# A change to a kernel

A Trainium2 kernel in raw Bass. Each change is traced through the code before it is run; then its result is given, and at the end why.

## The inputs

From the reference program:

~~~python
D_MODEL = 1024
BATCH = 1
SEQ = 256
DEPTH = 2
MIX_WIDTH = D_MODEL
GMLP_WIDTH = MIX_WIDTH // 2
N_GMLP_HEADS = 8
GMLP_HEAD_DIM = GMLP_WIDTH // N_GMLP_HEADS
CHUNK = 128
DIFF_WIDTH = MIX_WIDTH - GMLP_WIDTH
N_DIFF_HEADS = 4
DIFF_V_DIM = DIFF_WIDTH // N_DIFF_HEADS
DIFF_HEAD_DIM = DIFF_V_DIM // 2
BLOCK_Q = 128
IN_WIDTH = 2 * GMLP_WIDTH + 3 * DIFF_WIDTH
D_FF = ((8 * D_MODEL // 3 + 127) // 128) * 128
N_EXPERTS = 8
TOP_K = 2
D_FF_EXPERT = D_FF
N_DENSE = (DEPTH + 1) // 2
N_MOE = DEPTH // 2
N_MOD = 6
EPS = 1e-6
kernel_name = "hybrid_gmlp_diffattn_moe_adaln"
_drawn_inputs = setup_inputs
def setup_inputs(seed: int = 0) -> dict:
    key = jax.random.key(seed)
    ks = jax.random.split(key, 32)
    f32 = jnp.float32
    nrm = lambda k, shape, s: jax.random.normal(k, shape, f32) * s
    D = D_MODEL
    return {
        "x": nrm(ks[0], (BATCH, SEQ, D), 1.0),
        "c": nrm(ks[1], (BATCH, D), 1.0),
        "w_ada": nrm(ks[2], (DEPTH, D, N_MOD * D), 0.5 * D ** -0.5),
        "b_ada": nrm(ks[3], (DEPTH, N_MOD * D), 0.02),
        "norm1_g": 1.0 + nrm(ks[4], (DEPTH, D), 0.02),
        "norm2_g": 1.0 + nrm(ks[5], (DEPTH, D), 0.02),
        "w_in": nrm(ks[6], (DEPTH, D, IN_WIDTH), D ** -0.5),
        "w_out": nrm(ks[7], (DEPTH, MIX_WIDTH, D), MIX_WIDTH ** -0.5),
        "gmlp_vnorm_g": 1.0 + nrm(ks[8], (DEPTH, GMLP_WIDTH), 0.02),
        "gmlp_ws": nrm(ks[9], (DEPTH, N_GMLP_HEADS, CHUNK, CHUNK), CHUNK ** -0.5),
        "gmlp_bs": 1.0 + nrm(ks[10], (DEPTH, N_GMLP_HEADS, CHUNK), 0.1),
        "lam_q1": nrm(ks[11], (DEPTH, DIFF_HEAD_DIM), 0.1),
        "lam_k1": nrm(ks[12], (DEPTH, DIFF_HEAD_DIM), 0.1),
        "lam_q2": nrm(ks[13], (DEPTH, DIFF_HEAD_DIM), 0.1),
        "lam_k2": nrm(ks[14], (DEPTH, DIFF_HEAD_DIM), 0.1),
        "diff_subln_g": 1.0 + nrm(ks[15], (DEPTH, DIFF_V_DIM), 0.02),
        "ffn_w_gate": nrm(ks[16], (N_DENSE, D, D_FF), D ** -0.5),
        "ffn_w_up": nrm(ks[17], (N_DENSE, D, D_FF), D ** -0.5),
        "ffn_w_down": nrm(ks[18], (N_DENSE, D_FF, D), D_FF ** -0.5),
        "w_router": nrm(ks[19], (N_MOE, D, N_EXPERTS), D ** -0.5),
        "moe_w_gate": nrm(ks[20], (N_MOE, N_EXPERTS, D, D_FF_EXPERT), D ** -0.5),
        "moe_w_up": nrm(ks[21], (N_MOE, N_EXPERTS, D, D_FF_EXPERT), D ** -0.5),
        "moe_w_down": nrm(ks[22], (N_MOE, N_EXPERTS, D_FF_EXPERT, D), D_FF_EXPERT ** -0.5),
        "final_g": 1.0 + nrm(ks[23], (D,), 0.02),
    }
def setup_inputs(seed=0):
    import zlib
    import numpy as np
    out = dict(_drawn_inputs(seed))
    spreads = {}
    factors = {'norm1_g': 7.039,
     'norm2_g': 3.762,
     'gmlp_vnorm_g': 8.0,
     'lam_q1': 4.446,
     'lam_k1': 4.929,
     'lam_q2': 6.103,
     'lam_k2': 5.383,
     'diff_subln_g': 25.076,
     'final_g': 8.525}
    for name, (base, spread) in spreads.items():
        noise = np.random.default_rng([zlib.crc32(name.encode()), seed]).standard_normal(out[name].shape)
        drawn = base * np.exp(spread * noise) if base else spread * noise
        out[name] = __import__('jax').numpy.asarray(drawn.astype(out[name].dtype))
    for name, factor in factors.items():
        out[name] = (out[name] * factor).astype(out[name].dtype)
    return out
~~~

## The kernel

This version passes the check below. Parts that the changes do not touch are left out, as marked.

~~~python
import math
from contextlib import ExitStack
import numpy as np
import concourse.bass as bass
from concourse import mybir
from concourse.alu_op_type import AluOpType as ALU
ACT = mybir.ActivationFunctionType
AX = mybir.AxisListType
F32 = mybir.dt.float32
F32R = mybir.dt.float32r
I32 = mybir.dt.int32
U32 = mybir.dt.uint32
P = 128
D = 1024
KT = D // P
SEQ = 256
NT = SEQ // P
DEPTH = 2
GW = 512
NG = 8
GD = GW // NG
NH = 4
DV = 128
DH = 64
INW = 2 * GW + 3 * NH * DV
# ... lines 26 to 29 left out
CB = 512
EPS = 1e-6
NEG = -1e30
RING = 11
NB = 3
NB_MOE = 6
CHUNK = 2048
SUB = 1024
MOD_BLOCKS = 12
SPLITS_PER_BLOCK = 6
EXPERT_CHUNKS = 3 * NBLK
EXPERT_SPLITS = SPLITS_PER_BLOCK * NBLK
SILU_AFTER = [None, 1] + [0] * (NBLK - 2)
# ... lines 43 to 51 stand in the diff
def chunk_stream():
    s = [("ada", 0, j, half) for j in FIRST_ADA for half in range(2)]
    for layer in range(DEPTH):
        for j in range(INW // CB):
            for half in range(2):
# ... lines 57 to 67 stand in the diff
                    s += [("gate", 0, b, 0), ("up", 0, b, 0)]
                if BESIDE_FFN[b]:
                    s.append(("ada", *BESIDE_FFN[b], 0))
                if b >= 1:
                    s.append(("down", 0, b - 1, 0))
                if BESIDE_FFN[b]:
                    s.append(("ada", *BESIDE_FFN[b], 1))
    return s
def expert_chunks():
    s = []
# ... lines 78 to 83 left out
def trunk(nc, t, out):
    STREAM = chunk_stream()
    WHERE = {c: n for n, c in enumerate(STREAM)}
    ADA = [(c[1], c[2]) for c in STREAM if c[0] == "ada" and c[3] == 0]
# ... lines 88 to 91 left out
    S_OUT = [0, 0]
    S_IN[0] = 0
    S_OUT[0] = S_IN[0] + 4 * (INW // CB)
    S_FFN = S_OUT[0] + 4 * (D // CB)
    S_IN[1] = S_FFN + EXPERT_SPLITS
    S_OUT[1] = S_IN[1] + 4 * (INW // CB)
    S_MOE = S_OUT[1] + 4 * (D // CB)
# ... lines 99 to 104 left out
    with ctx:
# ... lines 106 to 115 left out
        raw = sb("raw", [P, RING, CHUNK])
        w_hi = sb("w_hi", [P, NB, SUB], F32R)
        w_lo = sb("w_lo", [P, NB, SUB], F32R)
        mod = sb("mod", [P, 6, D])
        at_mod = at[0] - 6 * D * 4
        x = sb("x", [P, NT, D])
        gain = sb("gain", [P, D])
# ... lines 123 to 125 left out
        before = sb("before", [P, P])
# ... lines 127 to 136 left out
        silu_c = sb("silu_c", [P, KT])
        c_rows = sb("c_rows", [KT, P])
        eps_col = sb("eps_col", [P, 1])
# ... lines 140 to 148 left out
        hT_hi = sb("hT_hi", [P, KT, SEQ], F32R)
        hT_lo = sb("hT_lo", [P, KT, SEQ], F32R)
# ... lines 151 to 156 left out
        gstat = sb("gstat", [P, 4 * NG * NT])
# ... lines 158 to 172 left out
        y_scaled = sb("y_scaled", [P, 2, CB], offset=zbase + NT * D * 4)
# ... lines 174 to 220 left out
        def hi_of(s):
            if s < S_MOE:
                return w_hi[:, s % NB, :]
            b = (s - S_MOE) % NB_MOE
            return more_hi[:, b, :] if b < NB else w_hi[:, (s - NB_MOE) % NB, :]
        def lo_of(s):
            if s < S_MOE:
                return w_lo[:, s % NB, :]
            b = (s - S_MOE) % NB_MOE
            if b < NB:
                return more_lo[:, b, :] if b < 2 else more_lo2[:, :]
            return w_lo[:, (s - NB_MOE) % NB, :]
        bank = [ctx.enter_context(nc.psum_tensor(f"bank{i}", [P, 512], F32)) for i in range(8)]
# ... lines 234 to 243 left out
        chunk_in = [sem(f"chunk_in{i}") for i in range(RING)]
        hi_done = sem("hi_done")
        split_done = sem("split_done")
        split_used = sem("split_used")
# ... lines 248 to 277 left out
        tr_lo = sem("tr_lo")
# ... lines 279 to 289 left out
        ua_done = sem("ua_done")
# ... lines 291 to 294 left out
        exp_done = sem("exp_done")
        a_done = sem("a_done")
        at_mm = sem("at_mm")
# ... lines 298 to 305 left out
        ob_done = sem("ob_done")
# ... lines 307 to 388 left out
        def taken(n, q):
            return 2 * n + q + 1
# ... lines 391 to 399 left out
        def _(sp):
# ... lines 401 to 405 left out
            for n, c in enumerate(STREAM):
                if n >= RING:
                    ahead = n + 1 if c[0] == "gate" else n
                    sp.wait_ge(split_done, freed(ahead - RING, STREAM[ahead - RING][0]))
# ... lines 410 to 418 left out
            def load_expert(e, turn):
                for j, (kind, b) in enumerate(EXPERT):
# ... lines 421 to 423 left out
                    sp.wait_ge(split_done, turn * EXPERT_SPLITS + freed(ahead - RING, past))
# ... lines 425 to 440 left out
        def _(pool):
# ... lines 442 to 445 left out
            pool.memset(eps_col[:, :], EPS).then_inc(pool_step, 1)
# ... lines 447 to 467 left out
            def bias(first, last):
                for i in range(first, last):
                    layer, j = ADA[i]
                    row = MOD_BLOCKS * layer + j
                    if i:
                        pool.wait_ge(bias_used, i)
                    pool.tensor_scalar(ada_bias[:, :], b_rows[:, :], ident[:, row:row + 1], 0.0, ALU.mult, ALU.add)\
                        .then_inc(bias_in, 1)
            def shift_h(i, dst, piece, quarters=(0, 2)):
                for n in quarters:
                    a, half = BY_HALF[n]
                    pool.wait_ge(h_scaled, 4 * i + n + 1)
                    cols = slice(CB * half, CB * half + CB)
                    pool.tensor_tensor(dst[:, a, cols], dst[:, a, cols], mod[:, piece, cols], ALU.add).then_inc(h_done, 1)
# ... lines 482 to 494 left out
            def v_scaled(layer):
                pool.wait_ge(vrstd_done, layer + 1)
                pool.wait_ge(vgain_in, 16 * (layer + 1))
                for a in range(NT):
                    va = z[:, a, GW:2 * GW]
                    vg = va.rearrange("p (g n) -> p g n", g=NG)
                    pool.tensor_tensor(vg, vg, gstat[:, NG * a:NG * a + NG].unsqueeze(2).to_broadcast([P, NG, GD]),
# ... lines 502 to 510 left out
            pool.wait_ge(consts, 1)
            pool.wait_ge(rows_in, 16)
            bias(0, 1)
            for i, name in enumerate(("lam_q1", "lam_k1", "lam_q2", "lam_k2")):
                broadcast(lam_rows[:, i, :, :], t[name].rearrange("l n -> (l n)"), lam_in)
            load_mixer(0)
            pool.dma_start(w_route[:, :, :], t["w_router"][0].rearrange("(k p) e -> p k e", p=P)).then_inc(route_in, 16)
            bias(1, 4)
            shift_h(0, h_tok, SH1, (0,))
            bias(4, 5)
# ... lines 521 to 531 stand in the diff
            bias(10, 14)
            load_mixer(1)
            bias(14, 18)
            load_gain(3)
            bias(18, 20)
            add_to_x(1, BY_TILE, y_scaled)
            shift_h(2, h_tok, SH1)
            load_vgain(1)
            bias(20, 21)
            v_squares(1)
            bias(21, 23)
            v_scaled(1)
            bias(23, 24)
            add_to_x(2, BY_HALF, y_scaled)
# ... lines 546 to 551 left out
        def _(act):
# ... lines 553 to 557 left out
            def split_hi(s, src, like, base=0):
                buffers = NB if s < S_MOE else NB_MOE
                if s >= NB:
                    act.wait_ge(split_used, base + (s - buffers + 1))
                act.activation(like(hi_of(s)), src, ACT.Copy).then_inc(hi_done, 1)
            def flat(ap):
# ... lines 564 to 566 left out
            def wait_chunk(kind, n, base=0):
                slot, count = slot_count(kind, n)
                act.wait_ge(chunk_in[slot], base + count)
            def std_of_rows(i, junk):
                order = BY_HALF if i % 2 else BY_TILE
                for n, (a, half) in enumerate(order):
# ... lines 573 to 576 left out
                    cols = slice(CB * half, CB * half + CB)
                    then(act.activation(junk[:, a, cols], x[:, a, cols], ACT.Square, accum_out=ssq[:, half, a:a + 1]))
                    if half == 0:
                        then(act.activation(mean0[:, a:a + 1], ssq[:, 0, a:a + 1], ACT.Identity,
                                            bias=eps_col[:, 0:1], scale=1.0 / D))
                    else:
                        act.activation(std[:, a:a + 1], ssq[:, 1, a:a + 1], ACT.Sqrt, bias=mean0[:, a:a + 1],
                                       scale=1.0 / D).then_inc(std_done, 1)
            def transposed_hi(dst, i, half):
                for a in range(NT):
                    act.wait_ge(tr_mm, 4 * i + 2 * half + a + 1)
                    act.activation(dst[:, 4 * half:4 * half + 4, P * a:P * a + P],
                                   tr_bank(i, half, a)[:, :].rearrange("p (k n) -> p k n", k=4),
                                   ACT.Copy).then_inc(tr_hi, 1)
            ada_no = [4]
            def modulation_hi():
                i = ada_no[0]
                ada_no[0] += 1
                act.wait_ge(split_done, taken(WHERE[("ada", *ADA[i], 1)], 1))
                act.wait_ge(ada_mm, i)
                act.activation(ada_hi[:, :], ada_acc[:, :], ACT.Copy).then_inc(ada_hi_done, 1)
            def beside(i, piece):
                if piece in (1, 2):
                    transposed_hi(hT_hi, i, piece - 1)
            act.wait_ge(c_mm, 1)
            act.activation(silu_c[:, :], bank[6][:, 0:KT], ACT.Silu).then_inc(silu_c_done, 1)
# ... lines 603 to 606 left out
            for layer in range(DEPTH):
                std_of_rows(2 * layer, h_tok)
                def z_block(j):
                    act.wait_ge(split_used, S_IN[layer] + 4 * (j + 1))
# ... lines 611 to 615 left out
                for j in range(INW // CB):
                    for half in range(2):
                        n = WHERE[("in", layer, j, half)]
                        wait_chunk("in", n)
                        for q in range(2):
                            split_hi(S_IN[layer] + 4 * j + 2 * half + q,
                                     raw[:, n % RING, q * SUB:(q + 1) * SUB], flat)
                            beside(3 * layer, 4 * j + 2 * half + q)
                        if half == 0 and j:
                            if BESIDE_IN[layer][j - 1]:
                                modulation_hi()
                            z_block(j - 1)
                        if half == 0 and j == INW // CB - 1:
                            act.wait_ge(vstat_done, NT * (layer + 1))
                            act.activation(gstat[:, 16:32], gstat[:, 0:16], ACT.Sqrt, bias=eps_col[:, 0:1],
                                           scale=1.0 / GD).then_inc(vstd_done, 1)
                modulation_hi()
                act.wait_ge(split_used, S_IN[layer] + 4 * (INW // CB))
                for a in range(NT):
                    act.wait_ge(qk_mm, 4 * layer + a + 1)
                    act.activation(qT[:, :, P * a:P * a + P], qk_bank(0, a)[:, :].rearrange("p (h n) -> p h n", h=NH),
                                   ACT.Copy).then_inc(qk_out_a, 1)
                z_block(INW // CB - 1)
                if layer == 0:
                    act.wait_ge(lam_dots, 1)
                    act.activation(lam_exp[:, :, :], lam_sum[:, :, :], ACT.Exp).then_inc(lam_exps, 1)
                def exponentials(h):
                    st = hstat[:, h % 2, :]
                    act.wait_ge(negmax, NH * layer + h + 1)
                    for m in range(2):
                        for a in range(NT):
                            cols = slice(0, P) if a == 0 else slice(P, 3 * P)
# ... lines 648 to 659 stand in the diff
                                   ACT.Copy).then_inc(o_out, 1)
                    for a in range(NT):
# ... lines 662 to 681 stand in the diff
                        if b < NBLK:
                            n = WHERE[("gate", 0, b, 0)]
                            wait_chunk("gate", n)
                            wait_chunk("up", n + 1)
                            for q in range(4):
                                split_hi(S_FFN + split_in_block(b, q), gu_raw(n, q), pairs)
                                beside(2, 4 * b + q)
                                if q == 1 and b and BESIDE_FFN[b - 1]:
                                    modulation_hi()
                        if b:
# ... lines 692 to 694 left out
                            n = WHERE[("down", 0, b - 1, 0)]
                            wait_chunk("down", n)
                            for c in range(2):
                                split_hi(S_FFN + down_split(b - 1, c), down_raw(n, c), flat)
                        if b < NBLK:
                            for a in range(NT):
                                if a == 0:
                                    act.wait_ge(gu_mm, b + 1)
                                else:
                                    act.wait_ge(split_used, S_FFN + split_in_block(b, 3) + 1)
# ... lines 705 to 721 left out
            def expert_out_hi(turn):
                act.wait_ge(put_done, turn * 2 + 2)
                act.wait_ge(zero_mm, 1)
                act.wait_ge(split_used, turn * EXPERT_SPLITS + S_MOE)
# ... lines 726 to 732 left out
            act.activation(slot_gate[:, :], eps_col[:, :], ACT.Copy).then_inc(put_done, 1)
            then(act.activation(e2[:, 0, :], eps_col[:, :], ACT.Silu))
            act.wait_ge(rounds_done, 1)
            n_turns = act.value_load(rounds[0:1, 0:1], min_val=NE, max_val=2 * NE)
            with act.Fori(0, n_turns) as i:
                ring = i * (16 * EXPERT_CHUNKS // RING)
                splits = i * EXPERT_SPLITS
                blocks = i * NBLK
                def silu_of(b):
                    act.wait_ge(split_used, splits + (S_MOE + split_in_block(b, 3) + 1))
# ... lines 743 to 746 left out
                def down_hi(b):
                    n = N0 + EWHERE[("down", b)]
                    wait_chunk("down", n, ring)
                    for c in range(2):
                        split_hi(S_MOE + down_split(b, c), down_raw(n, c), flat, splits)
                for b in range(NBLK):
# ... lines 753 to 755 left out
                    for q in range(4):
                        split_hi(S_MOE + split_in_block(b, q), gu_raw(n, q), pairs, splits)
# ... lines 758 to 777 left out
        def _(dve):
# ... lines 779 to 783 left out
            def split_lo(s, count, src, like, splits=0):
                dve.wait_ge(hi_done, splits + (s + 1))
                dve.tensor_tensor(like(lo_of(s)), src, like(hi_of(s).bitcast(F32)),
                                  ALU.subtract).then_inc(split_done, 1)
            def flat(ap):
# ... lines 789 to 794 left out
            def ada_out_block():
# ... lines 796 to 798 left out
                piece, half = divmod(j, 2)
# ... lines 800 to 816 left out
            def ada_half(half, tiles=range(4)):
                i = ada_no[0]
                layer, j = ADA[i]
                acc = ada_acc2[:, :] if i < 4 and i % 2 else ada_acc[:, :]
                start = 2 if i < 4 else 0
                if half == 0 and tiles[0] == start:
                    if 2 <= i <= 4:
                        dve.wait_ge(ada_mm, i - 1)
                    if i > 4:
                        dve.wait_ge(ada_split, i - 4)
                    dve.wait_ge(bias_in, i + 1)
                n = WHERE[("ada", layer, j, half)]
                dve.wait_ge(chunk_in[n % RING], landed(n))
                for q in tiles:
                    k = 4 * half + q
                    first = half == 0 and q == start
                    ins = dve.scalar_tensor_tensor(
                        out=acc, in0=raw[:, n % RING, CB * q:CB * q + CB], scalar=silu_c[:, k:k + 1],
                        in1=ada_bias[:, :] if first else acc, op0=ALU.mult, op1=ALU.add)
                    if first:
                        ins.then_inc(bias_used, 1)
                        dve.wait_ge(bias_used, i + 1)
                    elif q < 3:
                        then(ins)
                    else:
                        ins.then_inc(split_done, 2)
                        dve.wait_ge(split_done, taken(n, 1))
                if half == 1 and tiles[-1] == 3:
                    ada_no[0] += 1
            def modulation_lo():
                i = ada_lo_no[0]
                ada_lo_no[0] += 1
                dve.wait_ge(ada_hi_done, i - 3)
                dve.tensor_tensor(ada_lo[:, :], ada_acc[:, :], ada_hi[:, :].bitcast(F32), ALU.subtract)\
                   .then_inc(ada_split, 1)
            def ada_block():
                ada_half(0)
                ada_half(1)
            def ada_flush():
                while ada_evac[0] < ada_lo_no[0]:
                    ada_out_block()
            def norm(i, a_piece, b_piece, dst, quarters=range(4)):
                order = BY_HALF if a_piece is not None else BY_TILE
                for n in quarters:
# ... lines 861 to 864 left out
                    cols = slice(CB * half, CB * half + CB)
# ... lines 866 to 869 left out
                    if b_piece is not None and n % 2:
                        dve.wait_ge(h_scaled, 4 * i + n + 1)
                        dve.tensor_tensor(dst[:, a, cols], dst[:, a, cols], mod[:, b_piece, cols], ALU.add).then_inc(h_own, 1)
            def transposed_lo(hi, lo, i, half):
                for a in range(NT):
                    dve.wait_ge(tr_hi, 4 * i + 2 * half + a + 1)
                    dve.tensor_tensor(lo[:, 4 * half:4 * half + 4, P * a:P * a + P],
                                      tr_bank(i, half, a)[:, :].rearrange("p (k n) -> p k n", k=4),
                                      hi[:, 4 * half:4 * half + 4, P * a:P * a + P].bitcast(F32),
                                      ALU.subtract).then_inc(tr_lo, 1)
            def beside(i, piece):
                if piece in (0, 1):
                    transposed_lo(hT_hi, hT_lo, i, piece)
# ... lines 883 to 905 left out
            for layer in range(DEPTH):
                dve.wait_ge(ada_out, ada_evac[0])
                norm(2 * layer, SC1, SH1, h_tok, range(4) if layer else range(2, 4))
                for j in range(INW // CB):
                    for half in range(2):
                        n = WHERE[("in", layer, j, half)]
                        for q in range(2):
# ... lines 913 to 915 left out
                            if q == 0 and half == 0 and j and BESIDE_IN[layer][j - 1]:
                                modulation_lo()
                            if BESIDE_IN[layer][j]:
                                ada_half(half, (2 * q, 2 * q + 1))
                        if half == 1:
                            ada_flush()
# ... lines 922 to 939 left out
                        if (j, half) == (3, 1):
                            for a in range(NT):
                                dve.wait_ge(v_step, NT * layer + a + 1)
                                dve.tensor_reduce(gstat[:, NG * a:NG * a + NG],
                                                  z[:, a, 4 * CB:5 * CB].rearrange("p (g n) -> p g n", g=NG),
                                                  axis=AX.X, op=ALU.add).then_inc(vstat_done, 1)
                        if (j, half) == (INW // CB - 1, 0):
                            dve.wait_ge(vstd_done, layer + 1)
                            dve.reciprocal(gstat[:, 0:16], gstat[:, 16:32]).then_inc(vrstd_done, 1)
                modulation_lo()
                ada_flush()
                dve.wait_ge(split_used, S_IN[layer] + 4 * (INW // CB))
                for a in range(NT):
                    dve.wait_ge(qk_mm, 4 * layer + NT + a + 1)
                    dve.tensor_copy(kT[:, :, P * a:P * a + P],
                                    qk_bank(1, a)[:, :].rearrange("p (h n) -> p h n", h=NH)).then_inc(qk_out_v, 1)
                def head_max(h):
                    st = hstat[:, h % 2, :]
                    dve.wait_ge(sc_mm, NH * layer + h + 1)
                    for m in range(2):
                        for a in range(NT):
                            cols = slice(0, P) if a == 0 else slice(P, 3 * P)
                            ins = dve.reduce_max(st[:, 2 * m + a:2 * m + a + 1], score_bank(h, m)[:, cols], AX.X)
                            if m + a == 2:
                                then(ins)
                    dve.tensor_scalar(st[:, 4:8], st[:, 0:4], -DH ** -0.5, None, ALU.mult).then_inc(negmax, 1)
                def head_maps(h):
                    st = hstat[:, h % 2, :]
                    p1, p2 = prob[:, h % 2, 0, :], prob[:, h % 2, 1, :]
                    dve.wait_ge(exp_done, 4 * (NH * layer + h + 1))
                    then(dve.reciprocal(st[:, 12:16], st[:, 8:12]))
                    then(dve.tensor_tensor(st[:, 14:16], st[:, 14:16], lam[:, layer:layer + 1].to_broadcast([P, 2]), ALU.mult))
                    parts = [slice(0, P), slice(P, 3 * P)]
                    for a in range(NT):
                        ins = dve.tensor_scalar(p2[:, parts[a]], p2[:, parts[a]], st[:, 14 + a:15 + a], None, ALU.mult)
                        if a:
                            then(ins)
                    for a in range(NT):
                        ins = dve.scalar_tensor_tensor(out=p1[:, parts[a]], in0=p1[:, parts[a]],
                                                       scalar=st[:, 12 + a:13 + a], in1=p2[:, parts[a]],
                                                       op0=ALU.mult, op1=ALU.subtract)
                    ins.then_inc(a_done, 1)
                if layer == 0:
                    dve.wait_ge(lam_exps, 1)
                    then(dve.tensor_tensor(lam[:, :], lam_exp[:, 0, :], lam_exp[:, 1, :], ALU.subtract))
                    for i in range(DEPTH):
                        then(dve.tensor_scalar(lam[:, i:i + 1], lam[:, i:i + 1], 0.8 - 0.6 * math.exp(-0.3 * i), None, ALU.add))
                head_max(0)
                head_max(1)
                for half in range(2):
                    dve.wait_ge(vm_mm, 2 * layer + half + 1)
                    for g in range(4):
                        gg = 4 * half + g
# ... lines 993 to 1003 stand in the diff
                    for h in range(NH):
# ... lines 1005 to 1027 stand in the diff
                        if b < NBLK:
                            n = WHERE[("gate", 0, b, 0)]
                            for q in range(4):
                                split_lo(S_FFN + split_in_block(b, q), taken(n, q), gu_raw(n, q), pairs)
                                beside(2, 4 * b + q)
                                if q == 1 and b and BESIDE_FFN[b - 1]:
                                    modulation_lo()
                                if q >= 2 and BESIDE_FFN[b]:
                                    ada_half(0, (2 * q - 4, 2 * q - 3))
                        if b:
# ... lines 1038 to 1040 left out
                            n = WHERE[("down", 0, b - 1, 0)]
                            for c in range(2):
                                split_lo(S_FFN + down_split(b - 1, c), taken(n, c), down_raw(n, c), flat)
                                if c == 0 and BESIDE_FFN[b]:
                                    ada_half(1, (0, 1))
# ... lines 1046 to 1050 left out
                        if BESIDE_FFN[b]:
                            ada_half(1, (2, 3) if b else range(4))
                        ada_flush()
                    dve.wait_ge(ada_out, ada_evac[0])
                    scale_updates(1, BY_TILE, lambda a, half: bank[2 * a + half][:, :], G2,
                                  lambda a, half: dve.wait_ge(split_used, S_FFN + EXPERT_SPLITS), y_scaled)
# ... lines 1057 to 1161 left out
        def _(pe):
            def three(dst, a_hi, a_lo, b_hi, b_lo, first, last):
                pe.matmul(dst, a_hi, b_hi, start=first, stop=False)
                pe.matmul(dst, a_lo, b_hi, start=False, stop=False)
                return pe.matmul(dst, a_hi, b_lo, start=False, stop=last)
            ada_no = [4]
            def ada_first(i, half):
# ... lines 1169 to 1172 left out
                pe.wait_ge(chunk_in[n % RING], landed(n))
# ... lines 1174 to 1177 left out
                if half == 1:
                    pe.wait_ge(split_done, taken(n, 1))
                    acc = ada_acc2 if i % 2 else ada_acc
                    pe.matmul(dst, ones_r[:, :].bitcast(F32), acc[:, :], start=False, stop=True).then_inc(ada_mm, 1)
            def ada_sum():
                i = ada_no[0]
                ada_no[0] += 1
                layer, j = ADA[i]
                pe.wait_ge(ada_split, i - 3)
                pe.wait_ge(ada_out, i)
                pe.matmul(bank[7][:, :], ones_r[:, :], ada_hi[:, :], start=True, stop=False)
                pe.matmul(bank[7][:, :], ones_r[:, :], ada_lo[:, :], start=False, stop=True).then_inc(ada_mm, 1)
            def keep_warm(n, b=7):
                for _ in range(n):
                    pe.matmul(bank[b][:, :].rearrange("p (g n) -> p g n", g=4), ones_r[:, :],
                              ones_r[:, :].unsqueeze(1).to_broadcast([P, 4, P]), start=True, stop=True)
            def transposes(i, half, src, ready):
                for a in range(NT):
                    ready(a)
                    for k in range(4):
                        last = pe.transpose(tr_bank(i, half, a)[:, P * k:P * k + P], src(a, 4 * half + k), ident[:, :])
                    last.then_inc(tr_mm, 1)
# ... lines 1200 to 1202 left out
            def qk_transposes(layer):
                pe.wait_ge(z_out, NT * ((INW // CB) * layer + 4))
                for part in range(2):
                    for a in range(NT):
                        for h in range(NH):
                            c0 = 2 * GW + NH * DV * part + DV * h
                            last = pe.transpose(qk_bank(part, a)[:, P * h:P * h + P], z[:, a, c0:c0 + DV], ident[:, :])
                        last.then_inc(qk_mm, 1)
            def project(kind, layer, s0, blocks, evacuated, i, more):
                for j in range(blocks):
                    for sub in range(4):
                        if j == 0 and sub in (0, 2):
                            pe.wait_ge(tr_lo, 4 * i + 2 + sub)
# ... lines 1216 to 1219 left out
                        if kind == "in" and sub == 3 and j and BESIDE_IN[layer][j - 1]:
                            ada_sum()
# ... lines 1222 to 1228 left out
                        pe.wait_ge(split_done, taken(WHERE[(kind, layer, j, sub // 2)], sub % 2))
                        if sub == 0:
                            evacuated(j)
                        for a in range(NT):
                            for kk in range(2):
                                k = 2 * sub + kk
                                cols = slice(CB * kk, CB * kk + CB)
                                last = three(bank[2 * (j % 2) + a][:, :], hT_hi[:, k, P * a:P * a + P],
                                             hT_lo[:, k, P * a:P * a + P], hi_of(s)[:, cols], lo_of(s)[:, cols],
                                             k == 0, k == KT - 1)
                        last.then_inc(split_used, 1)
            pe.wait_ge(consts, 8)
            pe.wait_ge(first_in, 16)
            pe.transpose(bank[6][:, 0:KT], c_rows[:, :], ident[0:KT, 0:KT]).then_inc(c_mm, 1)
# ... lines 1243 to 1248 left out
            for layer in range(DEPTH):
                if layer:
                    keep_warm(WARM_NORM, 6)
# ... lines 1252 to 1255 left out
                project("in", layer, S_IN[layer], INW // CB, z_free, 3 * layer, lambda: h_transposes(3 * layer, 2 * layer, 1))
                ada_sum()
                def scores(h):
                    for a in range(NT):
                        for m in range(2):
                            dst = score_bank(h, m)
                            cols = slice(0, P) if a == 0 else slice(P, 3 * P)
                            rows = slice(DH * m, DH * m + DH)
                            pe.matmul(dst[:, cols], qT[rows, h, P * a:P * a + P], kT[rows, h, 0:P * (a + 1)],
                                      start=(a == 0), stop=False, skip_group_check=True)
                    for a in range(NT):
                        for m in range(2):
                            cols = slice(P * 2 * a, P * 2 * a + P)
                            last = pe.matmul(score_bank(h, m)[:, cols], ident_r[:, :], future[:, :],
                                             start=False, stop=True, skip_group_check=True)
                    last.then_inc(sc_mm, 1)
                pe.wait_ge(qk_out_a, NT * (layer + 1))
                pe.wait_ge(qk_out_v, NT * (layer + 1))
                scores(0)
                pe.wait_ge(z_out, NT * (INW // CB) * (layer + 1))
                scores(1)
                pe.wait_ge(ws_out, 2 * (layer + 1))
                pe.wait_ge(v_done, NT * (layer + 1))
                for half in range(2):
                    for g in range(4):
                        gg = 4 * half + g
# ... lines 1282 to 1297 stand in the diff
                    v0 = 2 * GW + 2 * NH * DV + DV * h
                    dst = FB * (h % 2)
                    pe.matmul(bank[6][:, dst:dst + DV], aT[:, 0:P], z[:, 0, v0:v0 + DV], start=True, stop=True)
# ... lines 1301 to 1319 stand in the diff
                    for b in range(NBLK + 1):
                        for q in range(4):
                            if q == 3 and b and BESIDE_FFN[b - 1]:
                                ada_sum()
                            if b < NBLK:
                                if b == 0 and q in (0, 2):
                                    pe.wait_ge(tr_lo, 4 * 2 + 2 + q)
                                if b == 0 and q == 1:
                                    h_transposes(2, 1, 1)
                                s = S_FFN + split_in_block(b, q)
                                pe.wait_ge(split_done, taken(WHERE[("gate", 0, b, 0)], q))
                                if q == 0 and b:
                                    pe.wait_ge(act_done, NT * b)
                                for a in range(NT):
                                    for kk in range(2):
                                        k = 2 * q + kk
                                        wh = hi_of(s).rearrange("p (g k n) -> p g k n", g=2, k=2)[:, :, kk, :]
                                        wl = lo_of(s).rearrange("p (g k n) -> p g k n", g=2, k=2)[:, :, kk, :]
                                        last = three(bank[4 + a][:, :].rearrange("p (g n) -> p g n", g=2),
                                                     hT_hi[:, k, P * a:P * a + P], hT_lo[:, k, P * a:P * a + P], wh, wl,
                                                     k == 0, k == KT - 1)
                                    if q == 3 and a == 0:
                                        last.then_inc(gu_mm, 1)
                                last.then_inc(split_used, 1)
# ... lines 1344 to 1350 left out
                        if b:
                            pe.wait_ge(fT_lo_done, b)
                            for c in range(2):
                                s = S_FFN + down_split(b - 1, c)
                                pe.wait_ge(split_done, taken(WHERE[("down", 0, b - 1, 0)], c))
                                for a in range(NT):
                                    for half in range(2):
                                        cols = slice(CB * half, CB * half + CB)
                                        last = three(bank[2 * a + half][:, :], fT_hi[:, a, P * c:P * c + P],
                                                     fT_lo[:, a, P * c:P * c + P], hi_of(s)[:, cols], lo_of(s)[:, cols],
                                                     b == 1 and c == 0, b == NBLK and c == 1)
                                last.then_inc(split_used, 1)
# ... lines 1363 to 1371 left out
            for a in range(NT):
                for k in range(KT):
                    last = pe.matmul(bank[4][:, NE * a:NE * a + NE], r_hT[:, k, P * a:P * a + P], w_route[:, k, :],
                                     start=(k == 0), stop=(k == KT - 1))
# ... lines 1376 to 1392 left out
            def scatter(turn):
# ... lines 1394 to 1396 left out
                for half in range(2):
                    cols = slice(CB * half, CB * half + CB)
# ... lines 1399 to 1412 left out
            with pe.Fori(0, n_turns) as i:
# ... lines 1414 to 1417 left out
                for b in range(NBLK + 1):
                    if b == 1:
                        pe.wait_ge(m_add, i * 4 + 5)
                    for q in range(4):
                        if b < NBLK:
                            s = S_MOE + split_in_block(b, q)
                            pe.wait_ge(split_done, splits + taken(N0 + EWHERE[("gate", b)], q))
# ... lines 1425 to 1430 left out
                            last.then_inc(split_used, 1)
# ... lines 1432 to 1449 left out
                    if b:
                        pe.wait_ge(m_tl, blocks + b)
                        for c in range(2):
                            s = S_MOE + down_split(b - 1, c)
                            pe.wait_ge(split_done, splits + taken(N0 + EWHERE[("down", b - 1)], c))
                            for half in range(2):
                                cols = slice(CB * half, CB * half + CB)
# ... lines 1457 to 1459 left out
                            last.then_inc(split_used, 1)
# ... lines 1461 to 1477 left out
~~~

## The check

Each version is built for the chip and then run in the instruction-level simulator with its race detector on. The run must end, and the outputs must be finite and agree with the reference within bounds. A version can fail by a data race, a semaphore race, a deadlock, NaN or inf, wrong values, a read of memory that it has not written, or a refusal by the build. The simulator fills memory that was never written with NaN and refuses most reads of bytes that still belong to an earlier tile.

## Change 1, to the kernel above

~~~diff
--- before.py
+++ after.py
@@ -43,9 +43,8 @@
 BY_HALF = [(0, 0), (1, 0), (0, 1), (1, 1)]
 BY_TILE = [(0, 0), (0, 1), (1, 0), (1, 1)]
 SH1, SC1, G1, SH2, SC2, G2 = range(6)
-BESIDE_IN = [[None, (0, 4), (0, 5), (0, 6), (0, 7)], [None, (1, 7), (1, 8), (1, 9), (1, 10)]]
-BESIDE_MIX = [(0, 8), (1, 11)]
-BESIDE_OUT = [(0, 9), None]
+BESIDE_IN = [[(0, 4), (0, 5), (0, 6), (0, 7), (0, 8)], [None, (1, 7), (1, 8), (1, 9), (1, 10)]]
+BESIDE_OUT = [(0, 9), (1, 11)]
 BESIDE_FFN = [(0, 10), (0, 11), (1, 0), (1, 1), (1, 2), (1, 3), (1, 4), (1, 5), (1, 6), None, None, None]
 FIRST_ADA = [2, 0, 3, 1]
 WARM_HEAD, WARM_MIX, WARM_NORM = 8, 16, 24
@@ -57,11 +56,9 @@
                 s.append(("in", layer, j, half))
                 if BESIDE_IN[layer][j]:
                     s.append(("ada", *BESIDE_IN[layer][j], half))
-        s += [("ada", *BESIDE_MIX[layer], half) for half in range(2)]
-        for j in range(D // CB):
-            s += [("out", layer, j, half) for half in range(2)]
-            if j == 0 and BESIDE_OUT[layer]:
-                s += [("ada", *BESIDE_OUT[layer], half) for half in range(2)]
+        s += [("out", layer, 0, 0), ("out", layer, 1, 0)]
+        for half in range(2):
+            s += [("ada", *BESIDE_OUT[layer], half), ("out", layer, half, 1)]
         if layer == 0:
             for b in range(NBLK + 1):
                 if b < NBLK:
@@ -521,11 +518,11 @@
             shift_h(0, h_tok, SH1, (2,))
             load_gain(1)
             load_vgain(0)
-            bias(5, 6)
+            bias(5, 7)
             v_squares(0)
-            bias(6, 8)
+            bias(7, 9)
             v_scaled(0)
-            bias(8, 10)
+            bias(9, 10)
             add_to_x(0, BY_HALF, y_scaled)
             shift_h(1, h_tok, SH2)
             load_gain(2)
@@ -648,12 +645,10 @@
                             act.activation(prob[:, h % 2, m, cols], score_bank(h, m)[:, cols], ACT.Exp,
                                            bias=st[:, 4 + 2 * m + a:5 + 2 * m + a], scale=DH ** -0.5,
                                            accum_out=st[:, 8 + 2 * m + a:9 + 2 * m + a]).then_inc(exp_done, 1)
-                exponentials(0)
-                for h in range(NH):
-                    if h + 1 < NH:
-                        exponentials(h + 1)
+                def head_out(h):
                     act.wait_ge(at_mm, NH * layer + h + 1)
                     act.activation(aT[:, :], bank[4 + h % 2][:, 0:3 * P], ACT.Copy).then_inc(at_out, 1)
+                def head_sums(h):
                     act.wait_ge(o_mm, NH * layer + h + 1)
                     act.activation(z[:, :, 2 * GW + DV * h:2 * GW + DV * h + DV],
                                    bank[6][:, FB * (h % 2):FB * (h % 2) + FB].rearrange("p (a n) -> p a n", a=NT),
@@ -662,20 +657,36 @@
                         c0 = FB * (h % 2) + DV * a
                         act.activation(vsq[:, DV * a:DV * a + DV], bank[6][:, c0:c0 + DV], ACT.Square,
                                        accum_out=gstat[:, 32 + NH * a + h:33 + NH * a + h]).then_inc(osq_done, 1)
+                def out_hi(piece):
+                    j, half = (piece // 2) % 2, piece // 4
+                    n = WHERE[("out", layer, j, half)]
+                    wait_chunk("out", n)
+                    q = piece % 2
+                    split_hi(S_OUT[layer] + piece, raw[:, n % RING, q * SUB:(q + 1) * SUB], flat)
+                exponentials(0)
+                exponentials(1)
+                head_out(0)
+                exponentials(2)
+                head_sums(0)
+                head_out(1)
+                exponentials(3)
+                head_sums(1)
+                head_out(2)
+                head_sums(2)
+                act.activation(gstat[:, 56:57], eps_col[:, :], ACT.Sqrt)
+                transposed_hi(hT_hi, 3 * layer + 1, 0)
+                out_hi(0)
+                head_out(3)
+                head_sums(3)
                 act.wait_ge(osq_done, NT * NH * (layer + 1))
                 act.activation(gstat[:, 40:48], gstat[:, 32:40], ACT.Sqrt, bias=eps_col[:, 0:1],
                                scale=1.0 / DV).then_inc(ostd_done, 1)
-                modulation_hi()
-                for j in range(D // CB):
-                    for half in range(2):
-                        n = WHERE[("out", layer, j, half)]
-                        wait_chunk("out", n)
-                        for q in range(2):
-                            split_hi(S_OUT[layer] + 4 * j + 2 * half + q,
-                                     raw[:, n % RING, q * SUB:(q + 1) * SUB], flat)
-                            beside(3 * layer + 1, 4 * j + 2 * half + q)
-                if BESIDE_OUT[layer]:
-                    modulation_hi()
+                for piece in range(1, 8):
+                    out_hi(piece)
+                    if piece == 3:
+                        transposed_hi(hT_hi, 3 * layer + 1, 1)
+                    if piece == 6:
+                        modulation_hi()
                 std_of_rows(2 * layer + 1, h_tok if layer == 0 else m_htok)
                 if layer == 0:
                     for b in range(NBLK + 1):
@@ -993,11 +1004,21 @@
                         ug = z[:, :, GD * gg:GD * gg + GD]
                         dve.scalar_tensor_tensor(out=ug, in0=bank[4 + half][:, 2 * GD * g:2 * GD * g + 2 * GD].rearrange("p (a n) -> p a n", a=NT),
                                                  scalar=bsT[:, gg:gg + 1], in1=ug, op0=ALU.add, op1=ALU.mult).then_inc(ua_done, 1)
-                for h in range(NH):
-                    head_maps(h)
-                    if h + 2 < NH:
-                        head_max(h + 2)
-                ada_block()
+                def out_lo(piece):
+                    j, half = (piece // 2) % 2, piece // 4
+                    n = WHERE[("out", layer, j, half)]
+                    q = piece % 2
+                    split_lo(S_OUT[layer] + piece, taken(n, q), raw[:, n % RING, q * SUB:(q + 1) * SUB], flat)
+                head_maps(0)
+                head_max(2)
+                head_maps(1)
+                head_max(3)
+                head_maps(2)
+                head_maps(3)
+                dve.wait_ge(at_mm, NH * (layer + 1))
+                transposed_lo(hT_hi, hT_lo, 3 * layer + 1, 0)
+                out_lo(0)
+                out_lo(1)
                 dve.wait_ge(ostd_done, layer + 1)
                 then(dve.reciprocal(gstat[:, 48:56], gstat[:, 40:48]))
                 for a in range(NT):
@@ -1005,23 +1026,22 @@
                         oh = z[:, a, 2 * GW + DV * h:2 * GW + DV * h + DV]
                         dve.scalar_tensor_tensor(out=oh, in0=oh, scalar=gstat[:, 48 + NH * a + h:49 + NH * a + h],
                                                  in1=subln[:, :], op0=ALU.mult, op1=ALU.mult).then_inc(ob_done, 1)
+                out_lo(2)
+                out_lo(3)
+                ada_half(0, (0, 1))
+                transposed_lo(hT_hi, hT_lo, 3 * layer + 1, 1)
+                ada_half(0, (2, 3))
+                out_lo(4)
+                ada_half(1, (0, 1))
+                out_lo(5)
+                ada_half(1, (2, 3))
+                out_lo(6)
                 modulation_lo()
-                for j in range(D // CB):
-                    for half in range(2):
-                        n = WHERE[("out", layer, j, half)]
-                        for q in range(2):
-                            split_lo(S_OUT[layer] + 4 * j + 2 * half + q, taken(n, q),
-                                     raw[:, n % RING, q * SUB:(q + 1) * SUB], flat)
-                            beside(3 * layer + 1, 4 * j + 2 * half + q)
-                    if j == 0 and BESIDE_OUT[layer]:
-                        ada_block()
-                ada_flush()
-                if BESIDE_OUT[layer]:
-                    modulation_lo()
+                out_lo(7)
                 ada_flush()
                 dve.wait_ge(ada_out, ada_evac[0])
                 scale_updates(2 * layer, BY_HALF, lambda a, half: bank[2 * half + a][:, :], G1,
-                              lambda a, half: dve.wait_ge(split_used, S_OUT[layer] + 4 * (half + 1)), y_scaled)
+                              lambda a, half: dve.wait_ge(split_used, S_OUT[layer] + 6 + 2 * half), y_scaled)
                 if layer == 0:
                     norm(1, SC2, SH2, h_tok)
                     for b in range(NBLK + 1):
@@ -1282,16 +1302,12 @@
                         last = pe.matmul(bank[4 + half][:, 2 * GD * g:2 * GD * g + 2 * GD].rearrange("p (a n) -> p a n", a=NT),
                                          wsT[:, gg, :], z[:, :, GW + GD * gg:GW + GD * gg + GD], start=True, stop=True)
                     last.then_inc(vm_mm, 1)
-                for h in range(NH):
-                    keep_warm(WARM_HEAD)
+                def head_map(h):
                     pe.wait_ge(a_done, NH * layer + h + 1)
-                    if h < 2:
-                        pe.wait_ge(ua_done, 8 * layer + 4 * (h + 1))
                     for i in range(3):
                         last = pe.transpose(bank[4 + h % 2][:, P * i:P * i + P], prob[:, h % 2, 0, P * i:P * i + P], ident[:, :])
                     last.then_inc(at_mm, 1)
-                    if h + 2 < NH:
-                        scores(h + 2)
+                def head_values(h):
                     pe.wait_ge(at_out, NH * layer + h + 1)
                     if h:
                         pe.wait_ge(osq_done, NT * (NH * layer + h))
@@ -1301,19 +1317,48 @@
                     pe.matmul(bank[6][:, dst + DV:dst + 2 * DV], aT[:, P:2 * P], z[:, 0, v0:v0 + DV], start=True, stop=False)
                     pe.matmul(bank[6][:, dst + DV:dst + 2 * DV], aT[:, 2 * P:3 * P], z[:, 1, v0:v0 + DV],
                               start=False, stop=True).then_inc(o_mm, 1)
+                pe.wait_ge(exp_done, 4 * (NH * layer + 1))
+                scores(2)
+                pe.wait_ge(ua_done, 8 * (layer + 1))
+                head_map(0)
+                pe.wait_ge(exp_done, 4 * (NH * layer + 2))
+                scores(3)
+                head_values(0)
+                keep_warm(WARM_HEAD)
+                head_map(1)
+                head_values(1)
+                keep_warm(WARM_HEAD)
+                head_map(2)
+                head_values(2)
                 def mix_tile(a, k):
                     c0 = P * k if k < 4 else 2 * GW + P * (k - 4)
                     return z[:, a, c0:c0 + P]
                 tr = 3 * layer + 1
-                keep_warm(WARM_MIX)
-                def o_transposes():
-                    transposes(tr, 1, mix_tile, lambda a: pe.wait_ge(ob_done, NH * (NT * layer + a + 1)))
-                    ada_sum()
-                transposes(tr, 0, mix_tile, lambda a: pe.wait_ge(ua_done, 8 * (layer + 1)))
-                project("out", layer, S_OUT[layer], D // CB, lambda j: None, tr,
-                        o_transposes)
-                if BESIDE_OUT[layer]:
-                    ada_sum()
+                def out_piece(piece):
+                    j, half, q = (piece // 2) % 2, piece // 4, piece % 2
+                    s = S_OUT[layer] + piece
+                    pe.wait_ge(split_done, taken(WHERE[("out", layer, j, half)], q))
+                    for a in range(NT):
+                        for kk in range(2):
+                            k = 4 * half + 2 * q + kk
+                            cols = slice(CB * kk, CB * kk + CB)
+                            last = three(bank[2 * j + a][:, :], hT_hi[:, k, P * a:P * a + P], hT_lo[:, k, P * a:P * a + P],
+                                         hi_of(s)[:, cols], lo_of(s)[:, cols], k == 0, k == KT - 1)
+                    last.then_inc(split_used, 1)
+                transposes(tr, 0, mix_tile, lambda a: None)
+                head_map(3)
+                head_values(3)
+                pe.wait_ge(tr_lo, 4 * tr + 2)
+                out_piece(0)
+                out_piece(1)
+                out_piece(2)
+                transposes(tr, 1, mix_tile, lambda a: pe.wait_ge(ob_done, NH * (NT * layer + a + 1)))
+                out_piece(3)
+                pe.wait_ge(tr_lo, 4 * tr + 4)
+                for piece in range(4, 8):
+                    out_piece(piece)
+                    if piece == 6:
+                        ada_sum()
                 if layer == 0:
                     keep_warm(WARM_NORM, 6)
                     h_transposes(2, 1, 0)
~~~

### Trace

1. Hunks in order.
- Constants: `BESIDE_IN[0]` gains a block at j=0; `BESIDE_MIX` goes; `BESIDE_OUT[1]` becomes (1,11).
- `chunk_stream`: out chunks become j0h0, j1h0, ada h0, j0h1, ada h1, j1h1. Ring slots of `raw`, `chunk_in`, `split_done`.
- Pool: `bias` ranges 5-7, 7-9, 9-10.
- ACT: heads reordered (`prob`, `aT`, bank 6), a Sqrt into `gstat[:, 56:57]`, `out_hi` pieces.
- DVE: heads, a new wait on `at_mm`, `out_lo` pieces between ada quarters, new `split_used` thresholds.
- PE: `scores(2)` and `scores(3)` earlier, mix transposes of half 0 before `head_map(3)`, pieces into banks 0-3.

2. Do chunk totals move the ring phase? Before the FFN, old: 8 + 10 + 8 + 2 + 4 + 2 = 34. New: 8 + 10 + 10 + 4 + 2 = 34. Layer 1: 10+8+2+4 = 24 against 10+8+4+2 = 24. Gate/up pairs therefore keep their slots, and `N0` stays. ADA order is still four first blocks, then (0,4)...(0,9), (0,10)...; (1,11) remains i=23.

3. Does the DVE take chunks in stream order? `taken(n,q)` is 2n+q+1. Call ada h0 chunk n. DVE: `out_lo(0..3)` gives +4, reaching 2n. `ada_half(0,(0,1))` gives none, `ada_half(0,(2,3))` ends with `then_inc(split_done, 2)`: 2n+2. `out_lo(4)` gives 2n+3, `out_lo(5)` 2n+4 (j0h1 is n+1). `ada_half(1,(2,3))` gives 2n+6, then pieces 6 and 7 give 2n+7 and 2n+8. Every value equals `taken` for its chunk, so PE waits are met by the right increments.

4. Pool bias against the in projection, layer 0. i=4 is now used at j=0: `bias(4,5)` runs after `shift_h(...,(0,))` and needs `bias_used` 4, from i=3. The DVE norm of quarter 2 precedes its loop, so Pool's second shift can finish. i=5 and 6 serve j=1, 2. i=7 at j=3 comes after `v_squares(0)`, which needs the v block j=1, evacuated by ACT at j=2; this does not need j=3. i=8 at j=4 comes from `bias(7,9)`, before `v_scaled(0)`, whose `vrstd_done` the DVE gives after `ada_half(0,...)` of j=4. No cycle. i=9 follows and is used in the out phase.

5. New ada block at j=0. `2 <= i <= 4` makes the DVE wait `ada_mm` 3, so the i=2 reader of `ada_acc` is finished. At j=1: ACT `modulation_hi` waits the ada h1 chunk, taken by the DVE in j=0. ACT's preceding split s=5 needs `split_used` 3, meaning PE sub 2 of j=0. That needs `tr_lo` and `split_done` already given before the DVE stops in `modulation_lo`. `ada_sum` at j=1 sub 3 then finds `ada_split` 1. Closed. Five sums in layer 0 (j=1..4 and after) match five blocks.

6. Heads: do the early scores overwrite something? PE waits `exp_done` 4 before `scores(2)`; the ACT exponentials follow `negmax`, so both readers of head 0's scores are done. `scores(3)` waits 8. `head_map(0)` waits `ua_done` 8(layer+1), covering banks 4 and 5. `head_map(2)` rewrites bank 4 after `at_out` 1, `head_map(3)` rewrites bank 5 after `at_out` 2. `prob` slot 0: `exponentials(2)` follows `head_out(0)`, which waits `at_mm` 1. Slot 1: `exponentials(3)` follows `head_out(1)`. `hstat` slot 0: `head_max(2)` follows `head_maps(0)`.

7. `aT` is single. `head_out(1)` follows `head_sums(0)`, which waits `o_mm` 1, so the PE read has ended. The same holds for heads 2 and 3. Bank 6: `head_values(h)` waits `osq_done` 2(4·layer+h), all readings of the previous head. For h=3 this is after `head_sums(2)`, ahead of `transposed_hi` in ACT's list. Closed.

8. Does `act.activation(gstat[:, 56:57], ...)` fit? `gstat` has 4·8·2 = 64 columns; printed users reach 55. `eps_col` is written long before. Its partition shape matches.

9. Mix transposes half 0 read `z` columns 0-511. `ua_done` was waited before `head_map(0)`, so the `None` hook lacks nothing. Where they land is `tr_bank(tr, 0, a)`, whose definition is left out. Would bank 5 be hit by `head_map(3)`? PE waits nothing from `tr_hi` before `head_map(3)`, so that would break; in banks 0-3 it is ordered: `head_values(2)` needs `at_out` 3, issued by ACT after `exponentials(3)`, and `out_piece(0)` waits `tr_lo` 4·tr+2. The printed lines do not place it.

10. Half 1 transposes now run with banks 0-3 all part way through sums (pieces 0-2). Placement in 2,3 would lose them, in 4,5 would be safe, since `head_values(3)` waited `at_out` 4. Again `tr_bank` decides and is left out. The signature takes `i`; for i=2 half 1 the gate sums occupy banks 4 and 5, so the placement must depend on something beyond one pair.

11. The DVE wait `at_mm` 4(layer+1) before `transposed_lo`: cycle? PE `head_map(3)` needs `a_done` 4 from `head_maps(3)`, earlier on the DVE, and nothing from `tr_lo`. It holds the write of `hT_lo` until the PE has read `prob`. Any sharing of addresses for `hT_hi` is in lines left out; its own previous readers ended with the in projection.

12. Out phase by hand. ACT `out_hi(3)` needs `split_used` S_OUT+1, from `out_piece(0)`. DVE `out_lo(1)` needs `out_hi(1)`, after `ostd_done`, which needs `osq_done` from `head_sums(3)`; PE reaches `head_values(3)` before any `tr_lo` wait. DVE then scales heads (`ob_done`), takes pieces 2 and 3; PE transposes half 1; ACT `transposed_hi(...,1)` follows piece 3, DVE `transposed_lo` follows. `out_hi(6)` needs piece 3 used, which is after those transposes. `modulation_hi` waits ada h1, taken before `out_lo(6)`. PE `ada_sum` after piece 6 needs `modulation_lo`, before `out_lo(7)`. All advance.

13. Arithmetic: piece p has j=(p//2)%2, k=4·half+2q+kk. j=0 sees k 0-3 in pieces 0,1 and 4-7 in 4,5; j=1 in 2,3 and 6,7. `start` falls on k=0 of each bank, `stop` on k=7. With `first_mm` only at k=0, each bank's sum survives interleaving with another bank, as the Trainium skill's PSUM page states (the clear covers only one bank). `scale_updates` waits S_OUT+6 for half 0 (piece 5) and +8 for half 1 (piece 7). Correct.

14. Bank 7: `keep_warm` in the heads follows `qk_out_v`, issued by the DVE after `ada_flush`. `ada_sum` waits `ada_out`. `keep_warm(WARM_NORM, 6)` comes after `ob_done`, which implies bank 6 is read out. `y_scaled` overlaps `z`, whose last transposes precede `split_used` +6.

15. Weighing: counts, bias order, buffers and the engine cycle all close. The riskiest new access is the half 0 transposes ahead of `head_map(3)`; `pe.wait_ge(tr_lo, 4 * tr + 2)` before `out_piece(0)` closes it for banks 0-3, while a placement in bank 5 would be a race. No printed line shows a fault, so a pass is forecast, with that placement as the remaining risk.

Verdict before the run: it passes the check (chance of passing: 69 in 100).

### Result

The version passed the check.

## Why change 1 passed

A near version deadlocked:

~~~text
DeadlockException: Deadlock detected!
simulate(): machine quiescent with 40 timeline(s) still parked — deadlock:
  core 0 I-1108: parked on SemWait { wait: SyncWait { sync_type: semaphore, id: 112, ant_name: Some("split_done"), wait_mode: sem_ge_imm, wait_value: Some(56), wait_reg: None }, receive_overhead_ns: 4 }
  core 0 I-215: parked on SemWait { wait: SyncWait { sync_type: semaphore, id: 112, ant_name: Some("split_done"), wait_mode: sem_ge_imm, wait_value: Some(50), wait_reg: None }, receive_overhead_ns: 0 }
[cut]
~~~

From that version to this one:

~~~diff
--- before.py
+++ after.py
@@ -519,9 +519,9 @@
             load_gain(1)
             load_vgain(0)
-            bias(5, 6)
+            bias(5, 7)
             v_squares(0)
-            bias(6, 8)
+            bias(7, 9)
             v_scaled(0)
-            bias(8, 10)
+            bias(9, 10)
             add_to_x(0, BY_HALF, y_scaled)
             shift_h(1, h_tok, SH2)
~~~

The easiest place to break was Pool's bias order. With `BESIDE_IN[0]` starting at j=0, ada block i=8 runs beside j=4. At (4, 0) the DVE calls `ada_half(0, ...)`, which needs `bias_in` 9. Only after both quarters does it issue `dve.reciprocal(...).then_inc(vrstd_done, 1)`. Pool's `v_scaled(0)` waits for that `vrstd_done`, so bias 8 must come earlier; `bias(7, 9)` before `v_scaled(0)` does this.

The near version kept `bias(6, 8)`, `v_scaled(0)`, `bias(8, 10)`. Pool waits for `vrstd_done` before producing bias 8, and the DVE waits for bias 8 before giving `vrstd_done`. The message names `split_done` 50 and 56. Chunk j=4 half 0 is n=24, so `taken(24, 1)` = 50; ada (0, 8) half 1 is n=27, so `taken(27, 1)` = 56, likely ACT's `modulation_hi`. `split_done` stops at 49, after the DVE's first lo split of j=4. The two parked waits follow from the Pool–DVE cycle; the part of the message shown names neither of its ends. The rule comes from the code: each in-order queue sits at a wait whose increment stands behind the other's wait.

The other change, `bias(5, 7)`, closes no cycle in the printed lines: `v_squares(0)` works on block 1, evacuated during j=2.

On a chip. No chip run of this version is shown, and a pass in the simulator leaves that open.

The trace in hindsight. Step 4 decided it: bias 8 "comes from `bias(7,9)`, before `v_scaled(0)`", and `vrstd_done` comes after `ada_half` of j=4. That is the cycle the near version closed. Recounted, the figures hold: 34 and 24 chunks, `taken` from 2n to 2n+8, five sums in layer 0. 

Steps 9 and 10 left the placement of `tr_bank` open because its definition is left out, and step 15 carried that doubt. The simulator pass settles it for the simulated run only: no race was reported, and the sums in banks 0-3 came out right. Step 11 also rested on left-out addresses for `hT_hi`.

To carry over. When work needing a produced operand moves one block earlier or is added beside the last block, list the producer's queue around its own waits, and check that each operand is issued before any wait whose increment the consumer gives only after using it.
